# A change to a kernel

A Trainium2 kernel in Tile for eight cores. Each change is traced through the code before it is run; then its result is given, and at the end why.

## The inputs

From the reference program:

~~~python
D_MODEL = 2048
BATCH = 1
SEQ = 256
DEPTH = 1
MEM_LEN = 256
HEAD_DIM = 128
CONV_WIDTH = D_MODEL // 2
ATTN_WIDTH = D_MODEL - CONV_WIDTH
N_ATTN_HEADS = ATTN_WIDTH // HEAD_DIM
CONV_KERNEL = 31
MOBA_BLOCK = 256
MOBA_TOPK = 3
MOBA_Q_CHUNK = 16
N_XATTN_HEADS = 4
XATTN_HEAD_DIM = 128
XATTN_WIDTH = N_XATTN_HEADS * XATTN_HEAD_DIM
D_FF = 5632
ROPE_THETA = 10000.0
RMS_EPS = 1e-6
LN_EPS = 1e-5
FFN_RES_SCALE = 0.5
IN_PROJ_WIDTH = 2 * CONV_WIDTH + 3 * ATTN_WIDTH
NEG_INF = -1e30
kernel_name = 'hybrid_conformer_moba_macaron_layer'
_drawn_inputs = setup_float32
def setup_float32(seed: int = 0) -> dict:
    key = jax.random.key(0)
    ks = jax.random.split(key, 26)
    L = DEPTH
    def w(k, shape, fan_in):
        return jax.random.normal(k, shape, jnp.float32) * (fan_in ** -0.5)
    def gain(k, n):
        return 1.0 + 0.05 * jax.random.normal(k, (L, n), jnp.float32)
    def small(k, shape):
        return 0.02 * jax.random.normal(k, shape, jnp.float32)
    return {
        'x': jax.random.normal(ks[0], (BATCH, SEQ, D_MODEL), jnp.float32),
        'mem': jax.random.normal(ks[1], (BATCH, MEM_LEN, D_MODEL), jnp.float32),
        'ffn1_pre_g': gain(ks[2], D_MODEL),
        'ffn1_w_gu': w(ks[3], (L, D_MODEL, 2 * D_FF), D_MODEL),
        'ffn1_w_down': w(ks[4], (L, D_FF, D_MODEL), D_FF),
        'ffn1_post_g': gain(ks[5], D_MODEL),
        'mix_pre_g': gain(ks[6], D_MODEL),
        'w_in': w(ks[7], (L, D_MODEL, IN_PROJ_WIDTH), D_MODEL),
        'conv_w_dw': w(ks[8], (L, CONV_KERNEL, CONV_WIDTH), CONV_KERNEL),
        'conv_b_dw': small(ks[9], (L, CONV_WIDTH)),
        'conv_ln_g': gain(ks[10], CONV_WIDTH),
        'conv_ln_b': small(ks[11], (L, CONV_WIDTH)),
        'w_out': w(ks[12], (L, CONV_WIDTH + ATTN_WIDTH, D_MODEL), CONV_WIDTH + ATTN_WIDTH),
        'mix_post_g': gain(ks[13], D_MODEL),
        'xattn_pre_g': gain(ks[14], D_MODEL),
        'mem_g': gain(ks[15], D_MODEL),
        'xattn_w_q': w(ks[16], (L, D_MODEL, XATTN_WIDTH), D_MODEL),
        'xattn_w_kv': w(ks[17], (L, D_MODEL, 2 * XATTN_WIDTH), D_MODEL),
        'xattn_w_o': w(ks[18], (L, XATTN_WIDTH, D_MODEL), XATTN_WIDTH),
        'xattn_post_g': gain(ks[19], D_MODEL),
        'ffn2_pre_g': gain(ks[20], D_MODEL),
        'ffn2_w_gu': w(ks[21], (L, D_MODEL, 2 * D_FF), D_MODEL),
        'ffn2_w_down': w(ks[22], (L, D_FF, D_MODEL), D_FF),
        'ffn2_post_g': gain(ks[23], D_MODEL),
    }
def setup_float32(seed=0):
    import zlib
    import numpy as np
    out = dict(_drawn_inputs(seed))
    spreads = {}
    factors = {'conv_ln_b': 4.165, 'ffn2_pre_g': 2.994, 'ffn2_post_g': 4.301}
    for name, (base, spread) in spreads.items():
        noise = np.random.default_rng([zlib.crc32(name.encode()), seed]).standard_normal(out[name].shape)
        drawn = base * np.exp(spread * noise) if base else spread * noise
        out[name] = __import__('jax').numpy.asarray(drawn.astype(out[name].dtype))
    for name, factor in factors.items():
        out[name] = (out[name] * factor).astype(out[name].dtype)
    return out
def setup_inputs():
    return {k: jnp.asarray(v).astype(jnp.bfloat16) for k, v in setup_float32(0).items()}
~~~

## The kernel

This version passes the check below.

~~~python
import numpy as np
import concourse.bass as bass
from concourse import mybir
from concourse.masks import make_identity
ALL = ("core_a", "core_b", "hbm")
P = 128
NCH = 16
FF = 704
BF = mybir.dt.bfloat16
F32 = mybir.dt.float32
AF = mybir.ActivationFunctionType
OP = mybir.AluOpType
AX = mybir.AxisListType
GROUPS = [list(range(8))]
WINDOW = 3
def input_shard_spec():
    return {
        "ffn1_w_down": (None, ALL, None),
        "ffn2_w_down": (None, ALL, None),
        "conv_w_dw": (None, None, ALL),
        "conv_b_dw": (None, ALL),
        "conv_ln_g": (None, ALL),
        "conv_ln_b": (None, ALL),
        "xattn_w_kv": (None, None, ALL),
    }
def _rope_tables():
    inv = 1.0 / (10000.0 ** (np.arange(0, 128, 2, dtype=np.float32) / np.float32(128)))
    ang = np.arange(256, dtype=np.float32)[:, None] * inv[None, :].astype(np.float32)
    c, s = np.cos(ang).T.astype(np.float32), np.sin(ang).T.astype(np.float32)
    t = np.zeros((128, 2, 256), np.float32)
    t[:64, 0], t[64:, 0] = c, c
    t[:64, 1], t[64:, 1] = s, -s
    return t
def kernel(tc, ins, outs):
    nc = tc.nc
    out = outs[0]
    PE, ACT, DVE, POOL, SP = nc.tensor, nc.scalar, nc.vector, nc.gpsimd, nc.sync
    pid = SP.partition_id()
    rope_dram = nc.inline_tensor(_rope_tables(), "rope_tables")
    SYNC = mybir.DependencyInfo(mybir.DependencyClass.Sync, mybir.DependencyReason.DATA)
    import contextlib
    with contextlib.ExitStack() as es:
        pool = es.enter_context(tc.sbuf_pool(name="per", bufs=1))
        tmp = es.enter_context(tc.sbuf_pool(name="tmp", bufs=1))
        pp = es.enter_context(tc.psum_pool(name="pp", bufs=1))
        def T(shape, dt, name, **k):
            return pool.tile(shape, dt, name=name, **k)
        def PS(shape, dt=F32, tag="big"):
            return pp.tile(shape, dt, name="ps_" + tag, tag=tag, bufs={"big": 6, "sm": 2}[tag])
        ACT.preload_act_table_set("natural_log_exp_and_others")
        loads = []
        plan = []
        def S(t, fn):
            plan.append((t, len(plan), fn))
        def run_plan():
            for _, _, fn in sorted(plan, key=lambda e: e[:2]):
                fn()
            plan.clear()
        def L(dst, src):
            d = SP.dma_start(out=dst, in_=src)
            if len(loads) >= WINDOW:
                tc.add_manual_dep(d.ins, loads[-WINDOW].ins.name, SYNC, reason="pace")
            loads.append(d)
        g1a = T([16, P], BF, "g1a")
        ACT.dma_start(out=g1a[:], in_=ins["ffn1_pre_g"][0].rearrange("(c p) -> c p", p=P))
        xin = [T([P, 2048], BF, f"xin{h}") for h in range(2)]
        for q in range(2):
            for h in range(2):
                L(xin[h][:, q * 1024:(q + 1) * 1024], ins["x"][0, h * P:(h + 1) * P, q * 1024:(q + 1) * 1024])
        def gu_tiles(n):
            w = ins[f"ffn{n}_w_gu"][0].rearrange("k (two n) -> k two n", two=2)
            ts = []
            for c in range(NCH):
                t = T([P, 2, FF], BF, f"wgu_{n}_{c}", tag=f"wgu{c}")
                L(t[:], w[c * P:(c + 1) * P, :, bass.ds(pid * FF, FF)])
                ts.append(t)
            return ts
        def dn_tiles(n):
            w = ins[f"ffn{n}_w_down"][0]
            ts = [None] * 6
            for k in (4, 5, 0, 1, 2, 3):
                t = wd5 if k == 5 else T([P, 2048], BF, f"wd_{n}_{k}", tag=f"wd{k}")
                if k < 5:
                    for q in range(2):
                        L(t[:, q * 1024:(q + 1) * 1024], w[k * P:(k + 1) * P, q * 1024:(q + 1) * 1024])
                elif n == 1:
                    POOL.memset(t[0:64, :], 0.0)
                    L(t[64:128, :], w[640:704, :])
                ts[k] = t
            return ts
        wd5 = T([P, 2048], BF, "wd5")
        hT = T([P, 6, 256], BF, "hT")
        DVE.memset(hT[0:64, 5, :], 0.0)
        wgu1 = gu_tiles(1)
        wd1 = dn_tiles(1)
        xo = T([32, 2048], BF, "xo", tag="U0")
        for h in range(2):
            L(xo[h * 16:(h + 1) * 16, :], ins["x"][0, bass.ds(pid * 16 + h * P, 16), :])
        rope = T([P, 2, 256], F32, "rope")
        L(rope[:], rope_dram[:, :, :])
        win_d = ins["w_in"][0].rearrange("k (s n) -> k s n", s=5)
        win = []
        for c in range(NCH):
            t = T([P, 5, P], BF, f"win{c}", tag=f"win{c}")
            L(t[:], win_d[c * P:(c + 1) * P, :, bass.ds(pid * P, P)])
            win.append(t)
        wo = T([P, 2, 2048], BF, "wo")
        for s in (1, 0):
            L(wo[:, s, :], ins["w_out"][0, bass.ds(pid * P + s * 1024, P), :])
        memin = [T([P, 2048], BF, f"memin{h}", tag=f"xin{h}") for h in range(2)]
        for h in range(2):
            for q in range(2):
                L(memin[h][:, q * 1024:(q + 1) * 1024], ins["mem"][0, h * P:(h + 1) * P, q * 1024:(q + 1) * 1024])
        wkv = T([P, NCH, P], BF, "wkv", tag="wkv")
        wkv_d = ins["xattn_w_kv"][0].rearrange("(c p) n -> p c n", p=P)
        for q in range(4):
            L(wkv[:, q * 4:(q + 1) * 4, :], wkv_d[:, q * 4:(q + 1) * 4, :])
        wxo = [T([P, 2048], BF, f"wxo{q}", tag=("xin0", "xin1", "wqa", "wkv")[q]) for q in range(4)]
        wxo_d = ins["xattn_w_o"][0].rearrange("(c p) n -> p c n", p=P)
        wqt = [T([P, 512], BF, f"wq{c}", tag=f"win{c}") for c in range(NCH)]
        wq_d = ins["xattn_w_q"][0].rearrange("(c p) n -> p c n", p=P)
        L(wxo[2][:], wxo_d[:, 2, :])
        for c in range(NCH):
            L(wqt[c][:], wq_d[:, c, :])
        for q in (0, 1, 3):
            L(wxo[q][:], wxo_d[:, q, :])
        wgu2 = gu_tiles(2)
        wd2 = dn_tiles(2)
        ident = T([P, P], BF, "ident")
        make_identity(nc, ident[:])
        g1 = T([P, P], BF, "g1")
        g2 = T([64, P], BF, "g2")
        vecs = ["ffn1_pre_g", "ffn1_post_g", "mix_pre_g", "mix_post_g", "xattn_pre_g", "xattn_post_g", "ffn2_pre_g", "ffn2_post_g"]
        for i, v in enumerate(vecs):
            POOL.dma_start(out=g1[i * 16:(i + 1) * 16, :], in_=ins[v][0].rearrange("(c p) -> c p", p=P))
        DVE.memset(g2[:], 0.0)
        POOL.dma_start(out=g2[0:16, :], in_=ins["mem_g"][0].rearrange("(c p) -> c p", p=P))
        POOL.dma_start(out=g2[16:47, :], in_=ins["conv_w_dw"][0])
        POOL.dma_start(out=g2[47:48, :], in_=ins["conv_b_dw"][:, :])
        POOL.dma_start(out=g2[48:49, :], in_=ins["conv_ln_g"][:, :])
        POOL.dma_start(out=g2[49:50, :], in_=ins["conv_ln_b"][:, :])
        ones_d = T([P, P], BF, "ones_d")
        DVE.memset(ones_d[:], 1.0 / 2048)
        ones_f = T([P, P], F32, "ones_f")
        DVE.memset(ones_f[:], 1.0)
        ones_8 = T([8, P], F32, "ones_8")
        DVE.memset(ones_8[:], 1.0 / 1024)
        eps_r = T([P, 1], F32, "eps_r")
        DVE.memset(eps_r[:], 1e-6)
        mask = T([P, P], BF, "mask")
        DVE.memset(mask[:], 0.0)
        POOL.affine_select(out=mask[:], in_=mask[:], pattern=[[-1, P]], compare_op=OP.is_ge, fill=-1e30, base=0, channel_multiplier=1)
        gX = T([P, NCH], F32, "gX")
        pst = PS([P, 16], BF, "sm")
        PE.transpose(pst[:], g1a[:], ident[0:16, 0:16])
        DVE.tensor_copy(gX[:], pst[:])
        def bc_tok(g, n=16):
            return g.unsqueeze(2).broadcast_to([P, NCH, n])
        def bc_chunk(r):
            return r.unsqueeze(1).broadcast_to([P, NCH, 16])
        def rows_T(rows, g, dst, q, tag="sm"):
            pt = PS([P, 4, 256], BF, tag)
            for j in range(4):
                c = q * 4 + j
                for h in range(2):
                    PE.transpose(pt[:, j, h * P:(h + 1) * P], rows[h][:, c * P:(c + 1) * P], ident[:])
            for j in range(4):
                c = q * 4 + j
                if j % 2:
                    ACT.activation(dst[:, c, :], pt[:, j, :], AF.Copy, scale=g[:, c:c + 1])
                else:
                    DVE.tensor_scalar(dst[:, c, :], pt[:, j, :], g[:, c:c + 1], None, op0=OP.mult)
        def rows_rms(rows, rB, h, t):
            def squares():
                ss = tmp.tile([P, 2], F32, name="ss", bufs=2)
                for q in range(2):
                    s = slice(q * 1024, (q + 1) * 1024)
                    junk = tmp.tile([P, 1024], BF, name="junk", tag="gl_s", bufs=2)
                    if q == 0:
                        ACT.activation(junk[:], rows[h][:, s], AF.Square, accum_out=ss[:, 0:1])
                    else:
                        DVE.scalar_tensor_tensor(junk[:], rows[h][:, s], 1.0, rows[h][:, s], op0=OP.mult, op1=OP.mult, accum_out=ss[:, 1:2])
                st = tmp.tile([P, 1], F32, name="sst", bufs=2)
                DVE.tensor_tensor(st[:], ss[:, 0:1], ss[:, 1:2], op=OP.add)
                rs = tmp.tile([P, 1], F32, name="rs1", bufs=2)
                ACT.activation(rs[:], st[:], AF.Ln, bias=eps_r[:], scale=1.0 / 2048)
                ACT.activation(rs[:], rs[:], AF.Exp, scale=-0.5)
                dg = tmp.tile([P, P], F32, name="dgr", bufs=2)
                DVE.tensor_scalar(dg[:], ident[:], rs[:], None, op0=OP.mult)
                S_[h] = dg
            def spread():
                pr = PS([P, P], F32, "sm")
                PE.matmul(pr[:], lhsT=ones_f[:], rhs=S_[h][:], start=True, stop=True)
                DVE.tensor_copy(rB[:, h * P:(h + 1) * P], pr[:])
            S_ = [None, None]
            S(t, squares)
            S(t + 3, spread)
        def sigmoid(e, g):
            ACT.activation(e, g, AF.Exp, scale=-1.0)
            ACT.activation(e, e, AF.Ln, bias=1.0)
            ACT.activation(e, e, AF.Exp, scale=-1.0)
        class GateUp:
            def __init__(self, w, rhs, rB, h):
                self.w, self.rhs, self.rB, self.h = w, rhs, rB, h
                self.banks = [PS([P, 2, 2, P]) for _ in range(3)]
                self.started = set()
            def mm(self, j, c):
                r = self.banks[j // 2][:, j % 2]
                w = self.w
                if j < 5:
                    for u in range(2):
                        st = j // 2 not in self.started
                        self.started.add(j // 2)
                        PE.matmul(r[:, u, :], lhsT=w[c][:, u, j * P:(j + 1) * P], rhs=self.rhs(c), start=st, stop=(c == NCH - 1), skip_group_check=True)
                else:
                    assert 2 in self.started
                    for u in range(2):
                        PE.matmul(r[u * 64:(u + 1) * 64, 0, :], lhsT=w[c][:, u, 640:704], rhs=self.rhs(c), start=False, stop=(c == NCH - 1), skip_group_check=True, tile_position=(0, u * 64))
            def k_major(self, c):
                for j in (4, 0, 1, 2, 3):
                    self.mm(j, c)
            def m_major(self, c0, ts):
                for t, b in zip(ts, (2, 0, 1)):
                    def step(b=b):
                        for j in (2 * b, 2 * b + 1):
                            for c in range(0 if j == 5 else c0, NCH):
                                self.mm(j, c)
                        self.evac(b)
                    S(t, step)
            def evac(self, b):
                r = self.banks[b]
                gs = tmp.tile([P, 2, 2, P], F32, name="gl_s", tag="gl_s", bufs=2)
                gc = tmp.tile([P, 2, P], F32, name="gl_g", bufs=2)
                e = tmp.tile([P, 2, P], F32, name="gl_e", bufs=2)
                cols = slice(self.h * P, (self.h + 1) * P)
                hTb = hT[:, 2 * b:2 * b + 2, cols]
                rB = self.rB
                if b < 2:
                    DVE.tensor_tensor(gs[:].rearrange("p a b t -> p (a b) t"), r[:].rearrange("p a b t -> p (a b) t"), rB.unsqueeze(1).broadcast_to([P, 4, P]), op=OP.mult)
                    DVE.tensor_scalar(gc[:], gs[:, :, 0, :], -40.0, None, op0=OP.max)
                    sigmoid(e[:], gc[:])
                    flush()
                    DVE.tensor_tensor(gs[:, :, 1, :], gc[:], gs[:, :, 1, :], op=OP.mult)
                    fins.append(lambda: DVE.tensor_tensor(hTb, gs[:, :, 1, :], e[:], op=OP.mult))
                else:
                    DVE.tensor_tensor(gs[:, 0], r[:, 0], rB.unsqueeze(1).broadcast_to([P, 2, P]), op=OP.mult)
                    DVE.tensor_tensor(gs[:, 1, 0, :], r[:, 1, 0, :], rB, op=OP.mult)
                    DVE.tensor_scalar(gc[:, 0, :], gs[:, 0, 0, :], -40.0, None, op0=OP.max)
                    DVE.tensor_scalar(gc[64:128, 1, :], gs[0:64, 1, 0, :], -40.0, None, op0=OP.max)
                    sigmoid(e[:, 0, :], gc[:, 0, :])
                    sigmoid(e[64:128, 1, :], gc[64:128, 1, :])
                    flush()
                    DVE.tensor_tensor(gs[:, 0, 1, :], gc[:, 0, :], gs[:, 0, 1, :], op=OP.mult)
                    DVE.tensor_tensor(gs[64:128, 1, 1, :], gc[64:128, 1, :], gs[64:128, 1, 0, :], op=OP.mult)
                    def fin():
                        DVE.tensor_tensor(hTb[:, 0, :], gs[:, 0, 1, :], e[:, 0, :], op=OP.mult)
                        DVE.tensor_tensor(hTb[64:128, 1, :], gs[64:128, 1, 1, :], e[64:128, 1, :], op=OP.mult)
                    fins.append(fin)
        fins = []
        def flush():
            while fins:
                fins.pop(0)()
        Y = [None, None]
        def new_Y(h, nm):
            Y[h] = T([P, 8, NCH, 16], BF, f"Y{h}_{nm}", tag=f"Y{h}")
            return Y[h]
        evac_flip = [0]
        def evac_Y(y, m0, ps, on=None):
            o = y[:, :, m0:m0 + 4, :].rearrange("p s m t -> p m s t")
            i = ps[:].rearrange("p (m s t) -> p m s t", m=4, s=8)
            evac_flip[0] ^= 1
            if on is None and evac_flip[0]:
                DVE.tensor_copy(o, i)
            else:
                ACT.copy(o, i)
        def down(w, hT, h, y, t, tag="big", on=None, order=(4, 5, 0, 1, 2, 3)):
            def group(q, ks):
                for j in range(4):
                    m = q * 4 + j
                    for k in ks:
                        PE.matmul(pd[q][:, j * P:(j + 1) * P], lhsT=w[k][:, m * P:(m + 1) * P], rhs=hT[:, k, h * P:(h + 1) * P],
                                  start=(j == 0 and k == order[0]), stop=(k == order[-1]), skip_group_check=True)
            pd = [None] * 4
            def early(q):
                pd[q] = PS([P, 512], F32, tag)
                group(q, order[:4])
            def late(q):
                group(q, order[4:])
                evac_Y(y(), q * 4, pd[q], on)
            def whole(q):
                pd[q] = PS([P, 512], F32, tag)
                group(q, order)
                evac_Y(y(), q * 4, pd[q], on)
            S(t, lambda: early(0))
            S(t + 1.0, lambda: early(1))
            S(t + 2.1, lambda: late(0))
            S(t + 2.6, lambda: late(1))
            S(t + 3.2, lambda: whole(2))
            S(t + 4.8, lambda: whole(3))
        def reduce_scatter(h, y, nm):
            R = T([P, NCH, 16], BF, f"R{h}_{nm}", tag=f"R{h}")
            with tc.collective(replica_groups=GROUPS, shared_outs=[R[:].rearrange("p c t -> p (c t)")], shared_ins=[y[:].rearrange("p s c t -> p s (c t)")], sems=1, stream=f"s{h}") as cc:
                src, dst = y[:].rearrange("p s c t -> p s (c t)"), R[:].rearrange("p c t -> p (c t)")
                inc = cc.remote_dma_broadcast_einops(dst, src, remote_sem=cc.sems[0], reduce="R p S n -> S p n", op=OP.add)
                cc.wait_inc(cc.sems[0], inc, acquire=[dst], acquire_for_writing=[src])
            return R
        def all_gather(h, u, nm, rv=None):
            U = T([P, 8, NCH, 16], BF, f"U{h}_{nm}", tag=f"U{h}")
            dst, src = U[:].rearrange("p r c t -> p r (c t)"), u[:].rearrange("p c t -> p (c t)")
            if rv is None:
                with tc.collective(replica_groups=GROUPS, shared_outs=[dst], sems=1, stream=f"s{h}") as cc:
                    inc = cc.remote_dma_broadcast_einops(dst, src, remote_sem=cc.sems[0], repeat="R p n -> S p R n")
                    cc.wait_inc(cc.sems[0], inc, acquire=[dst])
                return U
            rB = T([P, 8, 16], F32, f"rB{h}_{nm}", tag=f"rB{h}")
            with tc.collective(replica_groups=GROUPS, shared_outs=[dst, rB[:]], sems=2, stream=f"s{h}") as cc:
                inc = cc.remote_dma_broadcast_einops(dst, src, remote_sem=cc.sems[0], repeat="R p n -> S p R n")
                inc2 = cc.remote_dma_broadcast_einops(rB[:], rv[:], remote_sem=cc.sems[1], repeat="R p n -> S p R n")
                cc.wait_inc(cc.sems[0], inc, acquire=[dst])
                cc.wait_inc(cc.sems[1], inc2, acquire=[rB[:]])
            return U, rB[:].rearrange("p r t -> p (r t)")
        class Stats:
            def __init__(self, h):
                self.h = h
            def squares(self, v):
                self.sq = tmp.tile([P, NCH, 16], BF, name=f"st_sq{self.h}")
                ACT.activation(self.sq[:], v, AF.Square)
            def sums(self):
                self.ps = PS([P, 16], F32, "sm")
                for c in range(NCH):
                    PE.matmul(self.ps[:], lhsT=ones_d[:], rhs=self.sq[:, c, :], start=(c == 0), stop=(c == NCH - 1))
            def rsqrt(self):
                self.sums()
                r = tmp.tile([P, 16], F32, name=f"st_r{self.h}", bufs=2)
                ACT.activation(r[:], self.ps[:], AF.Ln, bias=eps_r[:])
                ACT.activation(r[:], r[:], AF.Exp, scale=-0.5)
                self.r = r
        def post_norm(y, gname, hprev, nm, h, t, done, pre=None):
            st = Stats(h)
            def first():
                st.squares(y())
                st.t1 = tmp.tile([P, NCH, 16], F32, name=f"pn_t1{h}", tag=f"wa{h}")
                DVE.tensor_tensor(st.t1[:], y(), bc_tok(GV[gname]), op=OP.mult)
            def last():
                hn = T([P, NCH, 16], F32, f"hres{h}_{nm}", tag=f"hres{h}_{'ab'[ord(nm) % 2]}")
                t2 = tmp.tile([P, NCH, 16], F32, name=f"pn_t2{h}", tag=f"wb{h}")
                DVE.tensor_tensor(t2[:], st.t1[:], bc_chunk(st.r[:]), op=OP.mult)
                DVE.tensor_tensor(hn[:], t2[:], hprev(), op=OP.add)
                u = None
                if pre is not None:
                    u = tmp.tile([P, NCH, 16], BF, name=f"pr_u{h}")
                    DVE.tensor_tensor(u[:], hn[:], bc_tok(GV[pre]), op=OP.mult)
                done(hn, u)
            S(t, first)
            S(t + 0.5, st.rsqrt)
            S(t + 1.2, last)
        def pre_scale(v, h, t, done):
            st = Stats(h)
            S(t, lambda: st.squares(v()))
            S(t + 0.5, st.rsqrt)
            S(t + 0.9, lambda: done(st.r))
        xT = T([P, NCH, 256], BF, "xT", tag="xT")
        rBx = T([P, 256], F32, "rBx", tag="rB_rows")
        for q in range(4):
            S(1 + q, lambda q=q: rows_T(xin, gX, xT, q, "big" if q < 2 else "sm"))
        for h in range(2):
            rows_rms(xin, rBx, h, 9.0 + h)
        gA = GateUp(wgu1, lambda c: xT[:, c, 0:P], rBx[:, 0:P], 0)
        gB = GateUp(wgu1, lambda c: xT[:, c, P:256], rBx[:, P:256], 1)
        tk = 7.3
        def K(g, c):
            nonlocal tk
            S(tk, lambda: g.k_major(c))
            tk += 0.66
        nb = 0
        for c in range(12):
            K(gA, c)
            if c % 3 != 2:
                K(gB, nb)
                nb += 1
        for c in range(nb, 11):
            K(gB, c)
        gA.m_major(12, (23.6, 25.5, 26.6))
        gB.m_major(11, (27.7, 29.7, 37.5))
        S(30.5, flush)
        S(38.3, flush)
        gT = T([P, 8, NCH], F32, "gT")
        g2T = T([P, 64], F32, "g2T")
        GV = {v: gT[:, i, :] for i, v in enumerate(vecs)}
        GV["mem_g"] = g2T[:, 0:16]
        conv_b, ln_g, ln_b = g2T[:, 47:48], g2T[:, 48:49], g2T[:, 49:50]
        diag = T([P, 31, P], BF, "diag")
        def gains():
            pst = PS([P, P], BF, "sm")
            PE.transpose(pst[:], g1[:], ident[:])
            DVE.tensor_copy(gT[:].rearrange("p a b -> p (a b)"), pst[:])
            for i in (1, 7):
                DVE.tensor_scalar(gT[:, i, :], gT[:, i, :], 0.5, None, op0=OP.mult)
            pst = PS([P, 64], BF, "sm")
            PE.transpose(pst[:], g2[:], ident[0:64, 0:64])
            DVE.tensor_copy(g2T[:], pst[:])
        S(14, gains)
        def diags():
            for k in range(31):
                DVE.tensor_scalar(diag[:, k, :], ident[:], g2T[:, 16 + k:17 + k], None, op0=OP.mult)
        S(14.5, diags)
        h0 = [T([P, NCH, 16], F32, f"h0_{h}", tag=f"hres{h}_a") for h in range(2)]
        def own_rows():
            pt = PS([P, NCH, 32], BF, "sm")
            for c in range(NCH):
                PE.transpose(pt[:, c, :], xo[:, c * P:(c + 1) * P], ident[0:32, 0:32])
            for h in range(2):
                DVE.tensor_copy(h0[h][:], pt[:, :, h * 16:(h + 1) * 16])
        S(38.0, own_rows)
        h1, h2, h3 = [None, None], [None, None], [None, None]
        U1, U2 = [None, None], [None, None]
        Rs = [None, None]
        uu, rr_ = [None, None], [None, None]
        def ffn_down(w, hT, h, t, tag, nm):
            S(t - 0.01, lambda: new_Y(h, nm))
            down(w, hT, h, lambda: Y[h], t, tag, "act" if tag == "sm" else None)
            def rs():
                Rs[h] = reduce_scatter(h, Y[h], nm)
            S(t + 6.6, rs)
        def into_mixer(h, t):
            def done(hn, u):
                h1[h], uu[h] = hn, u
            post_norm(lambda: Rs[h][:], "ffn1_post_g", lambda: h0[h][:], "1", h, t, done, "mix_pre_g")
            def ag(r):
                U1[h] = all_gather(h, uu[h], "m", r)
            pre_scale(lambda: h1[h][:], h, t + 2.0, ag)
        ffn_down(wd1, hT, 0, 31.0, "sm", "f1")
        ffn_down(wd1, hT, 1, 38.8, "big", "f1")
        S(47.0, lambda: L(wd5[64:128, :], ins["ffn2_w_down"][0, 640:704, :]))
        into_mixer(0, 41.2)
        into_mixer(1, 49.0)
        ybuf = T([P, 30 + 256], BF, "ybuf")
        DVE.memset(ybuf[:, 0:30], 0.0)
        kT = T([P, 256], BF, "kT")
        qT = T([P, 256], BF, "qT")
        Vn = T([P, 2, P], BF, "Vn")
        scale = float(P) ** -0.5
        mixT = [T([P, 2, P], BF, f"mixT{h}") for h in range(2)]
        def mixer(h, t):
            t0 = h * P
            c_ = {}
            def ht(shape, dt, name, tag=None):
                c_[name] = tmp.tile(shape, dt, name=f"{name}{h}", tag=f"{tag or name}{h}")
                return c_[name]
            def win_conv(c0):
                if c0 == 0:
                    c_["psG"] = PS([P, 2, P])
                for c in range(c0, c0 + 8):
                    for s in (1, 0):
                        PE.matmul(c_["psG"][:, s, :], lhsT=win[c][:, s, :], rhs=U1[h][0][:, :, c, :], start=(c == 0 and s == 1), stop=(c == NCH - 1), skip_group_check=True)
            def win_qkv(c0):
                if c0 == 0:
                    c_["psA"] = PS([P, 3, P])
                for c in range(c0, c0 + 8):
                    for s in (0, 1, 2):
                        PE.matmul(c_["psA"][:, s, :], lhsT=win[c][:, 2 + s, :], rhs=U1[h][0][:, :, c, :], start=(c == 0 and s == 0), stop=(c == NCH - 1), skip_group_check=True)
            def conv_glu():
                rB = U1[h][1]
                gs = ht([P, 2, P], F32, "cv_s", "wa")
                DVE.tensor_tensor(gs[:], c_["psG"][:], rB.unsqueeze(1).broadcast_to([P, 2, P]), op=OP.mult)
                gc = ht([P, P], F32, "cv_g")
                DVE.tensor_scalar(gc[:], gs[:, 1, :], -40.0, None, op0=OP.max)
                sigmoid(gc[:], gc[:])
                rr = ht([P, 2, P], F32, "rr", "wb")
                DVE.tensor_tensor(rr[:], rope[:, :, t0:t0 + P], rB.unsqueeze(1).broadcast_to([P, 2, P]), op=OP.mult)
                DVE.tensor_tensor(ybuf[:, 30 + t0:30 + t0 + P], gc[:], gs[:, 0, :], op=OP.mult)
            def conv():
                c_["pc"] = PS([P, P])
                for k in range(31):
                    PE.matmul(c_["pc"][:], lhsT=diag[:, k, :], rhs=ybuf[:, t0 + k:t0 + k + P], start=(k == 0), stop=(k == 30))
            def roping():
                psA, rr = c_["psA"], c_["rr"]
                m1 = ht([P, 2, P], F32, "rp1", "wc")
                DVE.tensor_tensor(m1[:], psA[:, 0:2, :], rr[:, 0:1, :].broadcast_to([P, 2, P]), op=OP.mult)
                m2 = ht([P, 2, P], F32, "rp2")
                for a, b in ((0, 64), (64, 0)):
                    DVE.tensor_tensor(m2[a:a + 64], psA[b:b + 64, 0:2, :], rr[b:b + 64, 1:2, :].broadcast_to([64, 2, P]), op=OP.mult)
                DVE.tensor_tensor(qT[:, t0:t0 + P], m1[:, 0, :], m2[:, 0, :], op=OP.add)
                DVE.tensor_tensor(kT[:, t0:t0 + P], m1[:, 1, :], m2[:, 1, :], op=OP.add)
                DVE.tensor_tensor(ht([P, P], BF, "vT")[:], psA[:, 2, :], U1[h][1], op=OP.mult)
            def conv_out():
                yc = ht([P, 2, P], F32, "yc")
                ACT.activation(yc[:, 1, :], c_["pc"][:], AF.Square, bias=conv_b)
                DVE.tensor_scalar(yc[:, 0, :], c_["pc"][:], conv_b, None, op0=OP.add)
            nk = (h + 1) * P
            def scores():
                c_["pS"] = PS([P, nk])
                PE.matmul(c_["pS"][:], lhsT=qT[:, t0:t0 + P], rhs=kT[:, 0:nk], start=True, stop=False, skip_group_check=True)
                PE.matmul(c_["pS"][:, t0:t0 + P], lhsT=ident[:], rhs=mask[:], start=False, stop=True, skip_group_check=True)
                c_["pv"] = PS([P, P], BF, "sm")
                PE.transpose(c_["pv"][:], c_["vT"][:], ident[:])
                ACT.copy(Vn[:, h, :], c_["pv"][:])
            def conv_stats():
                c_["pstat"] = PS([1, 256], F32)
                PE.matmul(c_["pstat"][:], lhsT=ones_f[:, 0:1], rhs=c_["yc"][:].rearrange("p a b -> p (a b)"), start=True, stop=True)
            def softmax():
                pS = c_["pS"]
                mx = ht([P, 1], F32, "mx")
                DVE.reduce_max(mx[:], pS[:], axis=AX.X)
                nb = ht([P, 1], F32, "nb")
                DVE.tensor_scalar(nb[:], mx[:], -scale, None, op0=OP.mult)
                stl = T([1, 256], F32, f"stl{h}")
                DVE.tensor_copy(stl[:], c_["pstat"][:])
                c_["ST"] = ST = T([8, 256], F32, f"ST{h}")
                with tc.collective(replica_groups=GROUPS, shared_outs=[ST[:]], sems=1, stream=f"s{h}") as cc:
                    inc = cc.remote_dma_broadcast_einops(ST[:], stl[:], remote_sem=cc.sems[0], repeat="R p n -> S (R p) n")
                    cc.wait_inc(cc.sems[0], inc, acquire=[ST[:]])
                pr = ht([P, nk], F32, "prb", "wb")
                sm = ht([P, 1], F32, "sm_")
                ACT.activation(pr[:], pS[:], AF.Exp, bias=nb[:], scale=scale, accum_out=sm[:])
                rc = ht([P, 1], F32, "rc")
                DVE.reciprocal(rc[:], sm[:])
                DVE.tensor_scalar(ht([P, nk], BF, "pnb")[:], pr[:], rc[:], None, op0=OP.mult)
            def probs_T():
                c_["pT"] = pT = PS([P, 2, P], BF, "sm")
                for b in range(h + 1):
                    PE.transpose(pT[:, b, :], c_["pnb"][:, b * P:(b + 1) * P], ident[:])
                DVE.tensor_copy(ht([P, 2, P], BF, "pTs")[:, 0:h + 1, :], pT[:, 0:h + 1, :])
            def values():
                pO = PS([P, P])
                for b in range(h + 1):
                    PE.matmul(pO[:], lhsT=Vn[:, b, :], rhs=c_["pTs"][:, b, :], start=(b == 0), stop=(b == h))
                ACT.copy(mixT[h][:, 1, :], pO[:])
            def norm():
                pM = PS([P, 2, P], F32, "sm")
                PE.matmul(pM[:].rearrange("p a b -> p (a b)"), lhsT=ones_8[:], rhs=c_["ST"][:], start=True, stop=True)
                mu2 = ht([P, P], F32, "mu2")
                ACT.activation(mu2[:], pM[:, 0, :], AF.Square)
                xc = ht([P, P], F32, "lnxc", "wc")
                DVE.tensor_tensor(xc[:], c_["yc"][:, 0, :], pM[:, 0, :], op=OP.subtract)
                var = ht([P, P], F32, "lnvar")
                DVE.scalar_tensor_tensor(var[:], mu2[:], -1.0, pM[:, 1, :], op0=OP.mult, op1=OP.add)
                DVE.tensor_scalar(var[:], var[:], 0.0, 1e-5, op0=OP.max, op1=OP.add)
                ACT.activation(var[:], var[:], AF.Ln)
                ACT.activation(var[:], var[:], AF.Exp, scale=-0.5)
                DVE.tensor_scalar(xc[:], xc[:], ln_g, None, op0=OP.mult)
                DVE.tensor_tensor(xc[:], xc[:], var[:], op=OP.mult)
                DVE.tensor_scalar(xc[:], xc[:], ln_b, -40.0, op0=OP.add, op1=OP.max)
                sigmoid(var[:], xc[:])
                DVE.tensor_tensor(mixT[h][:, 0, :], xc[:], var[:], op=OP.mult)
            pw = [None] * 4
            def wout(q, ss):
                if 1 in ss:
                    pw[q] = PS([P, 512])
                for s in ss:
                    for j in range(4):
                        m = q * 4 + j
                        PE.matmul(pw[q][:, j * P:(j + 1) * P], lhsT=wo[:, s, m * P:(m + 1) * P], rhs=mixT[h][:, s, :], start=(j == 0 and s == 1), stop=(s == 0), skip_group_check=True)
                if 0 in ss:
                    evac_Y(Y[h], q * 4, pw[q])
            def rs():
                Rs[h] = reduce_scatter(h, Y[h], "m")
            S(t, lambda: win_conv(0))
            S(t + 1.0, lambda: win_conv(8))
            S(t + 2.1, lambda: win_qkv(0))
            S(t + 2.2, conv_glu)
            S(t + 3.7, lambda: win_qkv(8))
            S(t + 5.3, conv)
            S(t + 5.4, roping)
            S(t + 7.45, scores)
            S(t + 7.5, conv_out)
            S(t + 8.0, conv_stats)
            S(t + 8.1, softmax)
            S(t + 9.3, probs_T)
            S(t + 9.9, values)
            S(t + 10.3, lambda: new_Y(h, "m"))
            for q in range(2):
                S(t + 10.4 + q * 0.2, lambda q=q: wout(q, (1,)))
            S(t + 11.0, norm)
            for q in range(2):
                S(t + 13.6 + q * 0.2, lambda q=q: wout(q, (0,)))
            for q in range(2, 4):
                S(t + 13.8 + q * 0.2, lambda q=q: wout(q, (1, 0)))
            S(t + 15.5, rs)
        memT = T([P, NCH, 256], BF, "memT", tag="xT")
        KV = T([P, 8, 256], BF, "KV")
        Vx = T([P, 2, 4, P], BF, "Vx")
        rBm = T([P, 256], F32, "rBm", tag="rB_rows")
        def memory(t):
            for q in range(4):
                S(t + q, lambda q=q: rows_T(memin, GV["mem_g"], memT, q))
            for h in range(2):
                rows_rms(memin, rBm, h, t + 3.5 + 0.5 * h)
            def kv():
                psk = PS([P, 256], F32)
                for c in range(NCH):
                    PE.matmul(psk[:], lhsT=wkv[:, c, :], rhs=memT[:, c, :], start=(c == 0), stop=(c == NCH - 1))
                kvo = T([P, 256], BF, "kvo")
                DVE.tensor_tensor(kvo[:], psk[:], rBm[:], op=OP.mult)
                with tc.collective(replica_groups=GROUPS, shared_outs=[KV[:]], sems=1, stream="k") as cc:
                    inc = cc.remote_dma_broadcast_einops(KV[:], kvo[:], remote_sem=cc.sems[0], repeat="R p n -> S p R n")
                    cc.wait_inc(cc.sems[0], inc, acquire=[KV[:]])
            def vt():
                for mb in range(2):
                    pv = PS([P, 4, P], BF, "sm")
                    for a in range(4):
                        PE.transpose(pv[:, a, :], KV[:, 4 + a, mb * P:(mb + 1) * P], ident[:])
                    DVE.tensor_copy(Vx[:, mb], pv[:])
            S(t + 7.4, kv)
            S(t + 11.0, vt)
        def xattn(h, t):
            c_ = {}
            def ht(shape, dt, name, tag=None):
                c_[name] = tmp.tile(shape, dt, name=f"{name}{h}", tag=f"{tag or name}{h}")
                return c_[name]
            def done(hn, u):
                h2[h], uu[h] = hn, u
            def setr(r):
                rr_[h] = r
            post_norm(lambda: Rs[h][:], "mix_post_g", lambda: h1[h][:], "2", h, t, done, "xattn_pre_g")
            pre_scale(lambda: h2[h][:], h, t + 1.9, setr)
            def queries(as_):
                if 0 in as_:
                    c_["pq"] = PS([P, 4, 16])
                for a in as_:
                    for c in range(NCH):
                        PE.matmul(c_["pq"][:, a, :], lhsT=wqt[c][:, a * P:(a + 1) * P], rhs=uu[h][:, c, :], start=(a == 0 and c == 0), stop=(c == NCH - 1), skip_group_check=True)
            def scores():
                q = ht([P, 4, 32], BF, "xq")
                DVE.memset(q[:], 0.0)
                DVE.tensor_tensor(q[:, :, 0:16], c_["pq"][:], rr_[h][:].unsqueeze(1).broadcast_to([P, 4, 16]), op=OP.mult)
                c_["pS"] = pS = PS([P, 256])
                for a in range(4):
                    PE.matmul(pS[a * 32:(a + 1) * 32, :], lhsT=q[:, a, :], rhs=KV[:, a, :], start=True, stop=True, tile_position=(0, a * 32), skip_group_check=True)
            def softmax():
                pS = c_["pS"]
                mx = ht([P, 1], F32, "xmx")
                DVE.reduce_max(mx[:], pS[:], axis=AX.X)
                nb = ht([P, 1], F32, "xnb")
                DVE.tensor_scalar(nb[:], mx[:], -scale, None, op0=OP.mult)
                pr = ht([P, 256], F32, "xpr", "wa")
                sm = ht([P, 1], F32, "xsm")
                ACT.activation(pr[:], pS[:], AF.Exp, bias=nb[:], scale=scale, accum_out=sm[:])
                rc = ht([P, 1], F32, "xrc")
                DVE.reciprocal(rc[:], sm[:])
                DVE.tensor_scalar(ht([P, 256], BF, "xpn")[:], pr[:], rc[:], None, op0=OP.mult)
            def probs_T():
                pT = PS([P, 2, P], BF, "sm")
                for b in range(2):
                    PE.transpose(pT[:, b, :], c_["xpn"][:, b * P:(b + 1) * P], ident[:])
                DVE.tensor_copy(ht([P, 2, P], BF, "xpTs")[:], pT[:])
            def values():
                pO = PS([P, 4, 16], F32, "sm")
                first = True
                for a in range(4):
                    for b in range(2):
                        PE.matmul(pO[:, a, :], lhsT=Vx[:, b, a, :], rhs=c_["xpTs"][:, b, a * 32:a * 32 + 16], start=first, stop=(b == 1), skip_group_check=True)
                        first = False
                DVE.tensor_copy(ht([P, 4, 16], BF, "xo_")[:], pO[:])
            def project():
                c_["py"] = py = PS([P, NCH, 16], F32)
                first = True
                for m in range(NCH):
                    for a in range(4):
                        PE.matmul(py[:, m, :], lhsT=wxo[a][:, m * P:(m + 1) * P], rhs=c_["xo_"][:, a, :], start=first, stop=(a == 3), skip_group_check=True)
                        first = False
            def done3(hn, u):
                h3[h], uu[h] = hn, u
            def ag(r):
                U2[h] = all_gather(h, uu[h], "f2", r)
            S(t + 2.0, lambda: queries((0, 1)))
            S(t + 2.7, lambda: queries((2, 3)))
            S(t + 4.2, scores)
            S(t + 5.0, softmax)
            S(t + 6.4, probs_T)
            S(t + 7.0, values)
            S(t + 7.5, project)
            post_norm(lambda: c_["py"][:], "xattn_post_g", lambda: h2[h][:], "3", h, t + 9.3, done3, "ffn2_pre_g")
            pre_scale(lambda: h3[h][:], h, t + 11.3, ag)
        mixer(0, 46.0)
        mixer(1, 54.0)
        memory(57.0)
        xattn(0, 65.5)
        xattn(1, 74.5)
        def ffn2_up(h, t):
            c_ = {}
            def start():
                U, rB = U2[h]
                g = c_["g"] = GateUp(wgu2, lambda c: U[:, :, c, :], rB, h)
                tail.mm, tail.evac = g.mm, g.evac
            tail = GateUp.__new__(GateUp)
            S(t - 0.01, start)
            for c in range(8):
                S(t + c * 0.66, lambda c=c: c_["g"].k_major(c))
            tail.m_major(8, (t + 5.3, t + 7.8, t + 10.0))
            S(t + 12.5, flush)
        def finish(h, t):
            c_ = {}
            def done(hn, u):
                c_["ub"] = ub = tmp.tile([P, NCH, 16], BF, name=f"pr_u{h}")
                DVE.tensor_copy(ub[:], hn[:])
            post_norm(lambda: Rs[h][:], "ffn2_post_g", lambda: h3[h][:], "4", h, t, done)
            def ag():
                c_["U"] = all_gather(h, c_["ub"], "fin")
            def back():
                c_["Uc"] = Uc = T([P, NCH, 8, 16], BF, f"Uc{h}", tag=f"Y{h}")
                DVE.tensor_copy(Uc[:], c_["U"][:].rearrange("p r c t -> p c r t"))
                of = T([P, 2048], BF, f"of{h}", tag=f"xin{h}")
                for q in range(4):
                    pt = PS([P, 4, P], BF, "sm")
                    for j in range(4):
                        PE.transpose(pt[:, j, :], Uc[:, q * 4 + j].rearrange("p r t -> p (r t)"), ident[:])
                    if q % 2:
                        ACT.copy(of[:, q * 512:(q + 1) * 512], pt[:].rearrange("p a b -> p (a b)"))
                    else:
                        DVE.tensor_copy(of[:, q * 512:(q + 1) * 512], pt[:].rearrange("p a b -> p (a b)"))
                SP.dma_start(out=out[0, h * P:(h + 1) * P, :], in_=of[:])
            S(t + 2.2, ag)
            S(t + 5.0, back)
        ffn2_up(0, 83.0)
        ffn_down(wd2, hT, 0, 97.0, "big", "f2")
        ffn2_up(1, 103.5)
        ffn_down(wd2, hT, 1, 117.0, "big", "f2")
        finish(0, 108.0)
        finish(1, 128.0)
        with tc.manual_schedule(engines={mybir.EngineType.PE, mybir.EngineType.Activation, mybir.EngineType.DVE}):
            run_plan()
~~~

## The check

Each version is built for the chip and then run in the instruction-level simulator with its race detector on. The run must end, and the outputs must be finite and agree with the reference within bounds. A version can fail by a data race, a semaphore race, a deadlock, NaN or inf, wrong values, a read of memory that it has not written, or a refusal by the build. The simulator fills memory that was never written with NaN and refuses most reads of bytes that still belong to an earlier tile. Tile gives a tile its slot at its first write; tiles of one tag take their slots in the order in which the code first writes them, while other ready work may be reordered; a deadlock over slots is found when the kernel is built.

## Change 1, to the kernel above

~~~diff
--- before.py
+++ after.py
@@ -63,7 +63,10 @@
             loads.append(d)
         g1a = T([16, P], BF, "g1a")
         ACT.dma_start(out=g1a[:], in_=ins["ffn1_pre_g"][0].rearrange("(c p) -> c p", p=P))
-        xin = [T([P, 2048], BF, f"xin{h}") for h in range(2)]
+        xT = T([P, NCH, 256], BF, "xT", tag="xT")
+        DVE.memset(xT[:, 0, 0:1], 0.0)
+        xin2 = T([P, 2, 2048], BF, "xin2", tag="xin")
+        xin = [xin2[:, h, :] for h in range(2)]
         for q in range(2):
             for h in range(2):
                 L(xin[h][:, q * 1024:(q + 1) * 1024], ins["x"][0, h * P:(h + 1) * P, q * 1024:(q + 1) * 1024])
@@ -91,6 +94,8 @@
         wd5 = T([P, 2048], BF, "wd5")
         hT = T([P, 6, 256], BF, "hT")
         DVE.memset(hT[0:64, 5, :], 0.0)
+        mo = T([32, 2048], BF, "mo", tag="U1")
+        L(mo[:], ins["mem"][0, bass.ds(pid * 32, 32), :])
         wgu1 = gu_tiles(1)
         wd1 = dn_tiles(1)
         xo = T([32, 2048], BF, "xo", tag="U0")
@@ -99,31 +104,29 @@
         rope = T([P, 2, 256], F32, "rope")
         L(rope[:], rope_dram[:, :, :])
         win_d = ins["w_in"][0].rearrange("k (s n) -> k s n", s=5)
-        win = []
+        win4 = [T([P, 4, 5, P], BF, f"win{g}", tag=f"win{g}") for g in range(4)]
         for c in range(NCH):
-            t = T([P, 5, P], BF, f"win{c}", tag=f"win{c}")
-            L(t[:], win_d[c * P:(c + 1) * P, :, bass.ds(pid * P, P)])
-            win.append(t)
+            L(win4[c // 4][:, c % 4], win_d[c * P:(c + 1) * P, :, bass.ds(pid * P, P)])
+        win = [win4[c // 4][:, c % 4] for c in range(NCH)]
         wo = T([P, 2, 2048], BF, "wo")
         for s in (1, 0):
             L(wo[:, s, :], ins["w_out"][0, bass.ds(pid * P + s * 1024, P), :])
-        memin = [T([P, 2048], BF, f"memin{h}", tag=f"xin{h}") for h in range(2)]
-        for h in range(2):
-            for q in range(2):
-                L(memin[h][:, q * 1024:(q + 1) * 1024], ins["mem"][0, h * P:(h + 1) * P, q * 1024:(q + 1) * 1024])
         wkv = T([P, NCH, P], BF, "wkv", tag="wkv")
         wkv_d = ins["xattn_w_kv"][0].rearrange("(c p) n -> p c n", p=P)
         for q in range(4):
             L(wkv[:, q * 4:(q + 1) * 4, :], wkv_d[:, q * 4:(q + 1) * 4, :])
-        wxo = [T([P, 2048], BF, f"wxo{q}", tag=("xin0", "xin1", "wqa", "wkv")[q]) for q in range(4)]
         wxo_d = ins["xattn_w_o"][0].rearrange("(c p) n -> p c n", p=P)
-        wqt = [T([P, 512], BF, f"wq{c}", tag=f"win{c}") for c in range(NCH)]
+        wxoA = T([P, 2, 2048], BF, "wxoA", tag="xT")
+        wxoB = [T([P, 2048], BF, f"wxo{q}", tag=("wqa", "wkv")[q - 2]) for q in (2, 3)]
+        wxo = [wxoA[:, 0, :], wxoA[:, 1, :], wxoB[0], wxoB[1]]
+        wq4 = [T([P, 4, 512], BF, f"wq{g}", tag=f"win{g}") for g in range(4)]
+        wqt = [wq4[c // 4][:, c % 4, :] for c in range(NCH)]
         wq_d = ins["xattn_w_q"][0].rearrange("(c p) n -> p c n", p=P)
-        L(wxo[2][:], wxo_d[:, 2, :])
-        for c in range(NCH):
-            L(wqt[c][:], wq_d[:, c, :])
-        for q in (0, 1, 3):
-            L(wxo[q][:], wxo_d[:, q, :])
+        for q in (2, 0, 1):
+            L(wxo[q][:, :], wxo_d[:, q, :])
+        for g in range(4):
+            L(wq4[g][:], wq_d[:, g * 4:(g + 1) * 4, :])
+        L(wxo[3][:, :], wxo_d[:, 3, :])
         wgu2 = gu_tiles(2)
         wd2 = dn_tiles(2)
         ident = T([P, P], BF, "ident")
@@ -359,7 +362,6 @@
             S(t, lambda: st.squares(v()))
             S(t + 0.5, st.rsqrt)
             S(t + 0.9, lambda: done(st.r))
-        xT = T([P, NCH, 256], BF, "xT", tag="xT")
         rBx = T([P, 256], F32, "rBx", tag="rB_rows")
         for q in range(4):
             S(1 + q, lambda q=q: rows_T(xin, gX, xT, q, "big" if q < 2 else "sm"))
@@ -411,7 +413,7 @@
                 PE.transpose(pt[:, c, :], xo[:, c * P:(c + 1) * P], ident[0:32, 0:32])
             for h in range(2):
                 DVE.tensor_copy(h0[h][:], pt[:, :, h * 16:(h + 1) * 16])
-        S(38.0, own_rows)
+        S(38.7, own_rows)
         h1, h2, h3 = [None, None], [None, None], [None, None]
         U1, U2 = [None, None], [None, None]
         Rs = [None, None]
@@ -432,8 +434,8 @@
         ffn_down(wd1, hT, 0, 31.0, "sm", "f1")
         ffn_down(wd1, hT, 1, 38.8, "big", "f1")
         S(47.0, lambda: L(wd5[64:128, :], ins["ffn2_w_down"][0, 640:704, :]))
-        into_mixer(0, 41.2)
-        into_mixer(1, 49.0)
+        into_mixer(0, 45.0)
+        into_mixer(1, 53.0)
         ybuf = T([P, 30 + 256], BF, "ybuf")
         DVE.memset(ybuf[:, 0:30], 0.0)
         kT = T([P, 256], BF, "kT")
@@ -577,21 +579,39 @@
             for q in range(2, 4):
                 S(t + 13.8 + q * 0.2, lambda q=q: wout(q, (1, 0)))
             S(t + 15.5, rs)
-        memT = T([P, NCH, 256], BF, "memT", tag="xT")
+        MT = T([P, 8, NCH, 32], BF, "MT", tag="xin")
         KV = T([P, 8, 256], BF, "KV")
         Vx = T([P, 2, 4, P], BF, "Vx")
-        rBm = T([P, 256], F32, "rBm", tag="rB_rows")
-        def memory(t):
-            for q in range(4):
-                S(t + q, lambda q=q: rows_T(memin, GV["mem_g"], memT, q))
-            for h in range(2):
-                rows_rms(memin, rBm, h, t + 3.5 + 0.5 * h)
+        mT = T([P, NCH, 32], BF, "mT")
+        def memory(t, tkv, tvt):
+            c_ = {}
+            def squares():
+                c_["ss"] = ss = tmp.tile([32, 1], F32, name="mss")
+                junk = tmp.tile([P, 1024], BF, name="junk", tag="gl_s", bufs=2)
+                c_["sb"] = sb = tmp.tile([32, 1], F32, name="msb")
+                ACT.activation(junk[0:32, :], mo[:, 0:1024], AF.Square, accum_out=ss[:])
+                junk = tmp.tile([P, 1024], BF, name="junk", tag="gl_s", bufs=2)
+                DVE.scalar_tensor_tensor(junk[0:32, :], mo[:, 1024:2048], 1.0, mo[:, 1024:2048], op0=OP.mult, op1=OP.mult, accum_out=sb[:])
+                DVE.tensor_tensor(ss[:], ss[:], sb[:], op=OP.add)
+                ACT.activation(ss[:], ss[:], AF.Ln, bias=eps_r[0:32, :], scale=1.0 / 2048)
+                ACT.activation(ss[:], ss[:], AF.Exp, scale=-0.5)
+                DVE.tensor_scalar(mo[:, 0:1024], mo[:, 0:1024], ss[:], None, op0=OP.mult)
+                ACT.activation(mo[:, 1024:2048], mo[:, 1024:2048], AF.Copy, scale=ss[:])
+            def turn():
+                pt = PS([P, NCH, 32], BF, "sm")
+                for c in range(NCH):
+                    PE.transpose(pt[:, c, :], mo[:, c * P:(c + 1) * P], ident[0:32, 0:32])
+                DVE.tensor_tensor(mT[:], pt[:], GV["mem_g"].unsqueeze(2).broadcast_to([P, NCH, 32]), op=OP.mult)
+                dst, src = MT[:].rearrange("p r c t -> p r (c t)"), mT[:].rearrange("p c t -> p (c t)")
+                with tc.collective(replica_groups=GROUPS, shared_outs=[dst], sems=1, stream="k") as cc:
+                    inc = cc.remote_dma_broadcast_einops(dst, src, remote_sem=cc.sems[0], repeat="R p n -> S p R n")
+                    cc.wait_inc(cc.sems[0], inc, acquire=[dst])
             def kv():
                 psk = PS([P, 256], F32)
                 for c in range(NCH):
-                    PE.matmul(psk[:], lhsT=wkv[:, c, :], rhs=memT[:, c, :], start=(c == 0), stop=(c == NCH - 1))
+                    PE.matmul(psk[:], lhsT=wkv[:, c, :], rhs=MT[:, :, c, :], start=(c == 0), stop=(c == NCH - 1))
                 kvo = T([P, 256], BF, "kvo")
-                DVE.tensor_tensor(kvo[:], psk[:], rBm[:], op=OP.mult)
+                DVE.tensor_copy(kvo[:], psk[:])
                 with tc.collective(replica_groups=GROUPS, shared_outs=[KV[:]], sems=1, stream="k") as cc:
                     inc = cc.remote_dma_broadcast_einops(KV[:], kvo[:], remote_sem=cc.sems[0], repeat="R p n -> S p R n")
                     cc.wait_inc(cc.sems[0], inc, acquire=[KV[:]])
@@ -601,8 +621,10 @@
                     for a in range(4):
                         PE.transpose(pv[:, a, :], KV[:, 4 + a, mb * P:(mb + 1) * P], ident[:])
                     DVE.tensor_copy(Vx[:, mb], pv[:])
-            S(t + 7.4, kv)
-            S(t + 11.0, vt)
+            S(t, squares)
+            S(t + 5.0, turn)
+            S(tkv, kv)
+            S(tvt, vt)
         def xattn(h, t):
             c_ = {}
             def ht(shape, dt, name, tag=None):
@@ -672,11 +694,11 @@
             S(t + 7.5, project)
             post_norm(lambda: c_["py"][:], "xattn_post_g", lambda: h2[h][:], "3", h, t + 9.3, done3, "ffn2_pre_g")
             pre_scale(lambda: h3[h][:], h, t + 11.3, ag)
-        mixer(0, 46.0)
-        mixer(1, 54.0)
-        memory(57.0)
-        xattn(0, 65.5)
-        xattn(1, 74.5)
+        mixer(0, 50.0)
+        mixer(1, 58.0)
+        memory(12.0, 64.0, 69.0)
+        xattn(0, 71.2)
+        xattn(1, 79.3)
         def ffn2_up(h, t):
             c_ = {}
             def start():
@@ -689,6 +711,7 @@
                 S(t + c * 0.66, lambda c=c: c_["g"].k_major(c))
             tail.m_major(8, (t + 5.3, t + 7.8, t + 10.0))
             S(t + 12.5, flush)
+        of2 = T([P, 2, 2048], BF, "of2", tag="xin")
         def finish(h, t):
             c_ = {}
             def done(hn, u):
@@ -700,7 +723,7 @@
             def back():
                 c_["Uc"] = Uc = T([P, NCH, 8, 16], BF, f"Uc{h}", tag=f"Y{h}")
                 DVE.tensor_copy(Uc[:], c_["U"][:].rearrange("p r c t -> p c r t"))
-                of = T([P, 2048], BF, f"of{h}", tag=f"xin{h}")
+                of = of2[:, h, :]
                 for q in range(4):
                     pt = PS([P, 4, P], BF, "sm")
                     for j in range(4):
@@ -709,14 +732,14 @@
                         ACT.copy(of[:, q * 512:(q + 1) * 512], pt[:].rearrange("p a b -> p (a b)"))
                     else:
                         DVE.tensor_copy(of[:, q * 512:(q + 1) * 512], pt[:].rearrange("p a b -> p (a b)"))
-                SP.dma_start(out=out[0, h * P:(h + 1) * P, :], in_=of[:])
+                SP.dma_start(out=out[0, h * P:(h + 1) * P, :], in_=of)
             S(t + 2.2, ag)
             S(t + 5.0, back)
-        ffn2_up(0, 83.0)
-        ffn_down(wd2, hT, 0, 97.0, "big", "f2")
-        ffn2_up(1, 103.5)
-        ffn_down(wd2, hT, 1, 117.0, "big", "f2")
-        finish(0, 108.0)
-        finish(1, 128.0)
+        ffn2_up(0, 85.8)
+        ffn_down(wd2, hT, 0, 99.0, "big", "f2")
+        ffn2_up(1, 105.0)
+        ffn_down(wd2, hT, 1, 118.0, "big", "f2")
+        finish(0, 111.0)
+        finish(1, 130.0)
         with tc.manual_schedule(engines={mybir.EngineType.PE, mybir.EngineType.Activation, mybir.EngineType.DVE}):
             run_plan()
~~~

### Trace

**Step 1. The hunks, in order.**
- `xT` moves up and gets `DVE.memset(xT[:, 0, 0:1], 0.0)`. `xin` becomes two views of `xin2` [128,2,2048], tag `xin`.
- `mo` [32,2048], tag `U1`, is loaded from rows `pid * 32` of `mem`.
- `win` becomes four tiles `win4`. `memin` goes. `wxo` 0 and 1 become `wxoA`, tag `xT`. `wqt` becomes views of four `wq4`, tags `win0..3`. Load order changes.
- The late `xT` goes. `own_rows` moves to 38.7 and `into_mixer` to 45 and 53.
- `memT` and `rBm` go. `MT` (tag `xin`), `mT`, `squares` and `turn` with an all-gather on stream `k` arrive. `kv` reads `MT`.
- Times of mixer, memory, xattn and ffn2 shift. `of` becomes halves of `of2`, tag `xin`.

**Step 2. Tag `xT`.** Does `wxoA` take the slot before `xT`? Its loads are traced before `run_plan`, so `rows_T` alone would come too late as first writer of `xT`. The added memset is written before `L(wxo[0]...)`, so `xT` is first. `wxoA` then waits for the last `xT` reader, `gB.m_major` at 37.5. Both tiles hold 8192 bytes. The memset column is overwritten by `rows_T` with c=0 before any matmul reads it.

**Step 3. Tag `xin`.** First writes: `xin2` by the first loads, `MT` by the gather in `turn` at 17.0, `of2` in `back` at 116. Readers of `xin2` are `rows_T` at 1 to 4 and `rows_rms` squares at 9 and 10, all before 17. `MT` is last read by `kv` at 64.0. Sizes: 2·2048·2 = 8·16·32·2 = 8192 bytes. Could a faster core write a peer's `MT` over live `xin2`? `shared_outs=[dst]` declares the buffer, so the peers' writes fall under the collective's handshake, whose code is not printed. For `of2`, halves 0 and 1 are disjoint, so the output DMA of half 0 does not meet the writes at 135.

**Step 4. Tags `U1` and `U0`.** `mo` is 4096 bytes per partition on 32 partitions, as is a `U` slot. Its last reader is `turn` at 17.0. `U1_m` is first written by the gather at 53.0+2.0+0.9 = 55.9. `xo` is read at 38.7, before `U0_m` at 47.9 and before `h0` is needed at 46.2.

**Step 5. Load chain.** Can a load stuck on a slot starve a plan step that must free that slot? Order: xin, mo, wgu1, wd1, xo, rope, win, wo, wkv, wxo2, wxo0, wxo1, wq4, wxo3, wgu2, wd2. `wxo0` needs `xT` free: that takes xin, mo, wgu1 and wd1, all earlier. `wq4` group 0 needs `win0` free: the last reader is `win_qkv(0)` of mixer 1 at 60.1, and group 3's is `win_qkv(8)` at 61.7. Those need wd1 and win, all earlier, and `wo` also precedes. `wxo3` on `wkv` waits for `kv` at 64.0, which needs wkv and `mo`. `wgu2` follows and is first used at 85.8. The late `wd5` load hangs on `loads[-3]`, a wd2 load, and its data is first needed at 99. No cycle appears.

**Step 6. `squares` at 12.0.** Operands: `mo` halves [32,1024], `junk[0:32, :]`, `ss` and `sb` [32,1]. Every byte read is written: `mo` wholly by its load, `ss` by the ACT accumulator, `sb` by the DVE one, `eps_r` by a memset. `junk` takes `gl_s` slots after the rows_rms ones at 9 and 10 and before the first `evac` at 23.6; nobody reads it. The Trainium skill's Vector engine page says a same-engine read of a fresh `[P,1]` statistic is stale without a wait; Tile tracks `ss`, `sb` and the in-place `mo` writes as tile dependencies and emits the semaphores. All DVE inputs start at partition 0. `AF.Copy` with `scale=ss[:]` is an ordinary pointer operand.

**Step 7. `turn` at 17.0.** `pt` [128,16,32] bf16 is 1024 bytes, within one bank. Each transpose writes 32 elements with unit step, even in count and starting at a multiple of 64 bytes, which meets the pairing rule on the skill's PSUM page. `mT` multiplies one PSUM tensor with an SBUF gain. `g2T` is written by `gains` at 14, before this read.

**Step 8. `kv`.** The gather puts core r's 32 tokens at `MT[:, r, c, :]`, and core r loaded tokens 32r to 32r+31. So `MT[:, :, c, :]` lists tokens 0,…,31, then 32, up to 255 for r=7, matching `psk` [128,256]. Row scaling is now done before the transpose, so dropping `rBm` from `kvo` is right: the factor is per token, mem_g is per channel, and the statistic divides by 2048 with eps 1e-6, as before. One further bf16 rounding of `mo` is added. Stream `k` now carries two collectives, at 17 and 64; `s0` and `s1` carry several in the same way.

**Step 9. PSUM slots in plan order.** `big` has six. At 58.0 mixer 0's `pstat` precedes mixer 1's `psG` by plan index. At 60.6 live are psA1, pw0, pw1; pc1 at 63.3 makes four; 63.4 frees psA1; pw0 and pw1 go by 63.8; `psk` at 64.0 opens and closes; pw2 and pw3 follow, and pS1 at 65.45. Later the three gate banks at 85.79 meet xattn 1's `py` at 86.8, freed at 88.6: four. `sm` tiles open and close inside one function except `down` at 31 to 33.6, where no other `sm` user falls. `vt` and `norm` tie at 69.0; each function frees its own.

**Step 10. Producers before consumers in the plan.** U1[0] 47.9 → 50; U1[1] 55.9 → 58; rs 65.5 → 71.2; rs 73.5 → 79.3; rr_ at 74.0 → scores 75.4; vt 69 → values 78.2; U2[0] 83.4 → 85.79; U2[1] 91.5 → 104.99; flush 98.3 → down 99; rs 105.6 → finish 111; flush 117.5 → 118; rs 124.6 → 130. Every Python name is set before it is read. `pr_u` is rewritten at 81.7, after the queries end at 73.9.

**Step 11. Views and space.** `xin[h][:, ...]`, `wxo[a][:, m * P:...]`, `wqt[c][:, ...]` and `win[c][:, s, :]` index views of rank 2 or 3 correctly. SBUF grows by `mT` 1024 bytes and two small tiles. The sum: persistent pool about 176,800 bytes before; temporaries 29,952 plus about 704 of padded columns; with 1,088 new, about 208,544. The skill gives about 208 KiB, leaving about 4.3 KB.

**Step 12. Weighing.** No step ended in a fault. The riskiest new access is the remote write of `MT` into the slot of `xin2`; it closes on `shared_outs=[dst]` together with the tag order, and `acquire=[dst]` covers the read at 64. What remains is the unprinted collective code and the thin space. The forecast is a pass.

Verdict before the run: it passes the check (chance of passing: 84 in 100).

### Result

The version passed the check.

## Why change 1 passed

A near version deadlocked:

~~~text
concourse.bass_interp.DeadlockException: Deadlock detected!
Tile MT_320 (needed by I-628, InstRemoteDMABroadcastHostgenTriggerAnt from kernel.py::605) is waiting for a slot of tag 'xin' of pool 'per' (bufs=1); all of that tag's slots are held by xin2_108.
Tile xT_300 (needed by I-336, InstTensorScalarPtr from kernel.py::173) is waiting for a slot of tag 'xT' (without tag= or offset=, a tile's tag is its name) of pool 'per' (bufs=1); all of that tag's slots are held by wxoA_200.
Tile wq0_203 (needed by I-210, InstDMACopy from kernel.py::60) is waiting for a slot of tag 'win0' of pool 'per' (bufs=1); all of that tag's slots are held by win0_172.
[cut]
~~~

From that version to this one:

~~~diff
--- before.py
+++ after.py
@@ -64,4 +64,6 @@
         g1a = T([16, P], BF, "g1a")
         ACT.dma_start(out=g1a[:], in_=ins["ffn1_pre_g"][0].rearrange("(c p) -> c p", p=P))
+        xT = T([P, NCH, 256], BF, "xT", tag="xT")
+        DVE.memset(xT[:, 0, 0:1], 0.0)
         xin2 = T([P, 2, 2048], BF, "xin2", tag="xin")
         xin = [xin2[:, h, :] for h in range(2)]
@@ -361,5 +363,4 @@
             S(t + 0.5, st.rsqrt)
             S(t + 0.9, lambda: done(st.r))
-        xT = T([P, NCH, 256], BF, "xT", tag="xT")
         rBx = T([P, 256], F32, "rBx", tag="rB_rows")
         for q in range(4):
~~~

The deciding rule is Tile's slot order, stated in the check: a tile gets its slot at its first write, and tiles of one tag are first written in code order. `xT` and `wxoA` share tag `xT`, of which the pool has one slot. The loads `L(wxo[q][:, :], wxo_d[:, q, :])` for q 0 and 1 are written in the code before `run_plan()`, while the ordinary first writes of `xT` are the scaled copies in `rows_T`, which run inside it. The line that keeps the order is `DVE.memset(xT[:, 0, 0:1], 0.0)`: it stands ahead of every load through `L`, so `xT` holds the slot first and `wxoA` waits for the last gate-up read of it, at 37.5.

The near version differs only by lacking that early tile and memset. Its message shows the result: "all of that tag's slots are held by wxoA_200" while `xT_300` waits. `wxoA` is freed only after its last reader, the `project` of `xattn(1, 79.3)` at 86.8, which stands behind `rows_T` in the manual order. So `rows_T` never finishes, the `rows_rms` reads of `xin2` behind it never run and `MT` waits for tag `xin`; `win0` stays unread and `wq0` waits for its slot. That deadlock gave no program.

The memset's value is harmless: `rows_T` overwrites the column with c=0 before any matmul reads it.

On a chip. No chip run of this version is shown, and a pass in the simulator leaves that open.

The trace in hindsight. Step 2 decided it: it names `wxoA`'s loads as traced before `run_plan`, says `rows_T` alone "would come too late", and closes on the memset, exactly what the near run shows. The recounts hold: 8192 bytes for both `xT` and `wxoA`, `psk` at 64.0, `pw2` and `pw3` at 64.2 and 64.4, and 29,952 bytes of temporaries.

Step 3 rested on left-out collective code for the write of `MT` over `xin2`. The pass settles that for the simulator, and also that the space sum of step 11 fits the build. Step 12 ranked the `MT` write as riskiest, though the place a near version really broke was step 2's.

To carry over. When a tile written only inside a deferred plan shares a single-slot tag with a later tile whose loads are issued directly, check which of them the code writes first. A reservation write must precede the later tile's loads and be overwritten before use.
